# A change to a kernel

A Trainium2 kernel in Tile. Each change is traced through the code before it is run; then its result is given, and at the end why.

## The inputs

From the reference program:

~~~python
D_MODEL = 1024
BATCH = 1
SEQ = 512
DEPTH = 1
CHUNK = 64
CONV_CH = D_MODEL
CONV_WIDTH = 31
SG_WIDTH = D_MODEL
SG_HEADS = 8
SG_HEAD_DIM = SG_WIDTH // SG_HEADS
SG_BLOCK = 128
N_GROUPS = 4
EXPERTS_PER_GROUP = 8
N_EXPERTS = N_GROUPS * EXPERTS_PER_GROUP
TOP_K = 2
D_EXPERT = D_MODEL // 2
EXPERT_BLOCK = 256
IN_COLS = 2 * CONV_CH + 2 * SG_WIDTH + 2 * D_MODEL
EPS = 1e-6
DEPTH_2 = 2
N_META = 16
MIX_WIDTH = D_MODEL
ATTN_WIDTH = MIX_WIDTH // 2
CONV_WIDTH_2 = MIX_WIDTH - ATTN_WIDTH
HEAD_DIM = 64
N_Q_HEADS = ATTN_WIDTH // HEAD_DIM
N_KV_HEADS = 2
GROUP = N_Q_HEADS // N_KV_HEADS
KV_WIDTH = N_KV_HEADS * HEAD_DIM
CONV_GROUPS = 8
CONV_K = 3
WINDOW = 128
BLOCK = 128
LEAD_PAD = BLOCK - N_META
ROPE_THETA = 500000.0
ROT_DIM = HEAD_DIM // 4
D_FF = 4 * D_MODEL
IN_WIDTH = ATTN_WIDTH + 2 * KV_WIDTH + 3 * CONV_WIDTH_2
_drawn_inputs = setup_inputs
def setup_inputs(seed=0):
    out = dict(first_inputs(seed))
    for name, value in second_inputs(seed + 1).items():
        if name != "x":
            out[name + "_2"] = value
    return out
def setup_inputs(seed=0):
    import zlib
    import numpy as np
    out = dict(_drawn_inputs(seed))
    spreads = {}
    factors = {'sg_ln_g': 8.712,
     'b_sg': 18.482,
     'b_router_group': 50.854,
     'b_router_expert': 31.675,
     'sinks_2': 8.0,
     'conv_b': 3.312,
     'conv_ln_g': 5.864,
     'conv_ln_b': 6.898,
     'b_conv_out': 2.813,
     'sg_ln_b': 23.046,
     'b_sg_out': 3.339,
     'b_out': 3.79,
     'norm_ffn_g': 5.009}
    for name, (base, spread) in spreads.items():
        noise = np.random.default_rng([zlib.crc32(name.encode()), seed]).standard_normal(out[name].shape)
        drawn = base * np.exp(spread * noise) if base else spread * noise
        out[name] = __import__('jax').numpy.asarray(drawn.astype(out[name].dtype))
    for name, factor in factors.items():
        out[name] = (out[name] * factor).astype(out[name].dtype)
    return out
~~~

## The kernel

This version passes the check below. Parts that the changes do not touch are left out, as marked.

~~~python
from collections import deque
from contextlib import ExitStack
import numpy as np
import concourse.bacc as _bacc
import concourse.bass as bass
import concourse.tile as tile
from concourse import mybir
from concourse.bass import ds
from concourse.bass_utils import run_bass_kernel_spmd
F32 = mybir.dt.float32
F32R = mybir.dt.float32r
BF16 = mybir.dt.bfloat16
I32 = mybir.dt.int32
AF = mybir.ActivationFunctionType
ALU = mybir.AluOpType
AX = mybir.AxisListType
PSUM = bass.MemoryType.PSUM
D = 1024
KC = 8
T = 512
NT = 4
EPS = 1e-6
TAPS = 31
UNIT = 1024
NE = 32
NSTAT = 2
NHEAVY = 6
KEY = 1024
# ... lines 29 to 42 stand in the diff
CKS = 39
PARTS = 5
COMB = 18
CWAIT = 3
GWAIT = 2
FIRST = 4
NFIN = 2
SQL = 3
ORDER = ("MH",) * 6 + ("MM",)
TURNS = (
    {
        "conv": (4, 12, 15, 16, 24, 24, 2, 4, 8), "mlp": (6, 10, 12, 15, 14, 24, 1, 4, 6),
        "end": (4, 8, 10, 15, 18, 21, 1, 4, 5),
    },
    {
        "conv": (7, 14, 15, 15, 24, 24, 1, 4, 5), "mlp": (4, 8, 11, 11, 18, 20, 1, 4, 5),
        "end": (6, 11, 14, 20, 15, 12, 2, 8, 24),
    },
)
SLOTS = (
    {
        "norm": 40, "rows": 49, "rest": 50, "keys": 54, "q0": 59, "q1": 59, "vrows": 61, "q2": 65, "q3": 70,
        "vtok": 66, "s00": 71, "e00": 74, "s01": 72, "e01": 74, "share0": 76, "f00": 78, "f01": 82, "f02": 79,
        "f03": 87, "v0": 88, "s10": 77, "e10": 77, "s11": 80, "e11": 82, "share1": 88, "f10": 90, "f11": 91,
        "f12": 94, "f13": 93, "v1": 97, "s20": 86, "e20": 88, "s21": 88, "e21": 92, "share2": 94, "f20": 97,
        "f21": 98, "f22": 100, "f23": 102, "v2": 107, "s30": 92, "e30": 93, "s31": 97, "e31": 98, "share3": 102,
        "f30": 111, "f31": 108, "f32": 107, "f33": 111, "v3": 113, "sum0": 101, "stat0": 108, "sum1": 118,
        "spread0": 114, "outs0": 115, "sm0": 74, "em0": 74, "sm1": 76, "em1": 76, "sharem": 77, "fm0": 91, "fm1": 92,
        "vm": 92,
    },
    {
        "norm": 40, "rows": 50, "rest": 54, "keys": 52, "q0": 55, "q1": 62, "vrows": 58, "q2": 63, "q3": 68,
        "vtok": 69, "s00": 69, "e00": 73, "s01": 74, "e01": 74, "share0": 79, "f00": 81, "f01": 83, "f02": 85,
        "f03": 87, "v0": 88, "s10": 77, "e10": 77, "s11": 82, "e11": 84, "share1": 87, "f10": 88, "f11": 91,
        "f12": 93, "f13": 95, "v1": 96, "s20": 83, "e20": 85, "s21": 90, "e21": 90, "share2": 95, "f20": 97,
        "f21": 99, "f22": 101, "f23": 103, "v2": 104, "s30": 93, "e30": 93, "s31": 95, "e31": 98, "share3": 103,
        "f30": 105, "f31": 110, "f32": 107, "f33": 111, "v3": 112, "sum0": 100, "stat0": 106, "sum1": 114,
# ... lines 80 to 86 stand in the diff
    def __init__(self, spec):
        self.at, n = {}, 0
        for name, w in spec:
            self.at[name] = (n, w)
            n += w
        self.n = n
C1 = Cols([
    ("g_mix", 8), ("b_a1", 8), ("b_a2", 8), ("b_u", 8), ("b_ga", 8), ("b_gb", 8),
    ("conv_b", 8), ("cln_g", 8), ("cln_b", 8), ("b_co", 8), ("b_so", 8), ("b_out", 8),
    ("g_ffn", 8), ("g_fin", 8), ("g_sg", 8), ("conv_w", 8 * TAPS),
])
CS = Cols([
    ("ident", 128), ("tri", 128), ("ii", 64), ("eye32", 32), ("iota64", 64), ("iota128", 128), ("iota32", 32),
    ("g4", 4), ("e8", 8), ("sort", 32), ("cap", 32), ("off", 1), ("pid", 1), ("p64", 1), ("p3", 1),
])
C2 = Cols([("pre", 8), ("post", 8), ("mpre", 8), ("mpost", 8), ("ag", 4), ("cg", 4), ("cw", 12)])
class Stream:
    def __init__(self, nc, raw, parts, ahead):
        self.nc, self.raw, self.parts, self.ahead = nc, raw, parts, ahead
        self.todo, self.ready, self.split = deque(), deque(), 0
        self.late, self.loaded, self.lag = deque(), deque(), False
        self.n, self.spare = 0, {}
    def plan(self, *sources):
        self.todo.extend((s, True) for s in sources)
    def plan_raw(self, *sources):
        self.todo.extend((s, False) for s in sources)
    def _emit(self):
        nc = self.nc
        self.load(1)
        w, cut = self.loaded.popleft()
        if not cut:
            self.ready.append((w, None))
            return
        hi = self.parts.tile([128, UNIT], F32R, tag="whi", name="whi")
        lo = self.parts.tile([128, UNIT], F32R, tag="wlo", name="wlo")
        nc.scalar.activation(hi, w, AF.Copy)
        self.late.append((lo, w, hi))
        if not self.lag:
            self.lower()
        self.ready.append((hi, lo))
        self.split += 1
    def lower(self, n=99):
        for _ in range(min(n, len(self.late))):
            lo, w, hi = self.late.popleft()
            self.nc.vector.tensor_tensor(lo, w, hi.bitcast(F32), op=ALU.subtract)
    def begin(self, n, parts):
        src, m = [self.todo.popleft()[0] for _ in range(n)], UNIT // parts
        w = [self.raw.tile([128, UNIT], F32, tag="raw", name="raw") for _ in range(n)]
        for _ in range(n):
            self.ready.append((self.parts.tile([128, UNIT], F32R, tag="whi", name="whi"),
                               self.parts.tile([128, UNIT], F32R, tag="wlo", name="wlo")))
            self.split += 1
        pieces = [(i, slice(j * m, j * m + m)) for j in range(parts) for i in range(n)]
        self.cuts = deque((w[i], self.ready[i], s) for i, s in pieces)
        return [lambda i=i, s=s: self.nc.sync.dma_start(w[i][:, s], src[i][:, s]) for i, s in pieces]
    def cut(self, n):
        for _ in range(n):
            w, (hi, lo), s = self.cuts.popleft()
            self.nc.scalar.activation(hi[:, s], w[:, s], AF.Copy)
            self.nc.vector.tensor_tensor(lo[:, s], w[:, s], hi[:, s].bitcast(F32), op=ALU.subtract)
    def load(self, n):
        while self.todo and len(self.loaded) < n:
            src, cut = self.todo.popleft()
            new = self.spare.get(self.n)
            w = new() if new else self.raw.tile([128, UNIT], F32, tag="raw", name="raw")
            self.n += 1
            s = src() if callable(src) else src
            if isinstance(w, list):
                for i, t in enumerate(w):
                    self.nc.sync.dma_start(t, s[:, i * T:i * T + T])
            else:
                self.nc.sync.dma_start(w, s)
            self.loaded.append((w, cut))
    def take(self):
        if not self.ready:
            self._emit()
        w = self.ready.popleft()[0]
        return w if isinstance(w, list) else [w[:, :T], w[:, T:]]
    def get(self, ahead=None):
        self.prefetch(1 + (self.ahead if ahead is None else ahead))
# ... lines 167 to 170 left out
    def prefetch(self, n):
        while (self.todo or self.loaded) and (not self.ready or self.split < n and len(self.ready) - self.split < 6):
            self._emit()
class Kernel:
# ... lines 175 to 188 left out
    def dense(self, ps, x, w=None, ks=range(KC)):
# ... lines 190 to 220 left out
        self.nc.tensor.matmul(ps, self.ones, diag, start=True, stop=True)
# ... lines 222 to 249 left out
    def bank(self, name, shape=(128, T)):
        return self.ps.tile(list(shape), F32, tag="bank", bufs=8, name=name)
    def block1(self, x1):
        nc, tc, a, ws = self.nc, self.tc, self.a, self.ws
        chunk, bank, col = self.chunk, self.bank, self.col
# ... lines 255 to 279 left out
        held = []
# ... lines 281 to 290 left out
        def fetch(n):
            ws.lag = True
            ws.prefetch(n)
# ... lines 294 to 296 left out
        def products(ps, x, ahead=4):
# ... lines 298 to 304 left out
        with ExitStack() as es:
            rp = es.enter_context(tc.tile_pool(name="rp1", bufs=1, side="right", reuse_waits="tile"))
            def tmp(name, dt=F32):
                return rp.tile([128, T], dt, tag="tmp", bufs=5, name=name)
            def small(name):
                return rp.tile([128, NT], F32, tag="small", bufs=4, name=name)
            act(rp.tile([128, 1], F32, name="soon"), self.eps, AF.Sqrt)
# ... lines 312 to 314 left out
            loads = [lambda c=c: nc.sync.dma_start(x1[c], a["xT"][c]) for c in range(KC)]
            for load in w[:1] + loads[:1] + w[1:2] + loads[1:3] + w[2:3] + loads[3:4] + w[3:] + loads[4:]:
                load()
# ... lines 318 to 320 left out
            for c in range(KC):
# ... lines 322 to 324 left out
                act(hi, x1[c], AF.Copy, scale=col("g_mix", c))
# ... lines 326 to 328 left out
                act(sq[c], x1[c], AF.Square)
                stt(lo, x1[c], col("g_mix", c), hi.bitcast(F32), op0=ALU.mult, op1=ALU.subtract)
                xg.append((hi, lo))
                if c == KC - 1:
                    ws.prefetch(3)
# ... lines 334 to 343 left out
            def rms_rows(diag):
# ... lines 345 to 347 left out
                act(rp.tile([128, 1], F32, name="early"), self.eps, AF.Sigmoid)
                bg.extend((1.3, lambda c=c: normed(c)) for c in range(KC))
                bg.append(first.pop())
            def normed(c):
                n, hl = tmp("xn"), (chunk("xnh", F32R), chunk("xnl", F32R))
                stt(n, x1[c], col("g_mix", c), rsb, op0=ALU.mult, op1=ALU.mult)
# ... lines 354 to 358 left out
            wst = rp.tile([128, 8, 128], F32, name="wst")
            rows = {}
            ones_r = rp.tile([2, 128], F32R, name="ones_r")
            act(ones_r, self.ones[:2], AF.Copy)
            ypad = TAPS - 1
            A, y = [None] * KC, x1
            def padded(name):
                return rp.tile([128, T + ypad], F32, tag="A", bufs=KC, name=name)
# ... lines 367 to 487 left out
            st = rp.tile([128, NT, 2, 6], F32, name="st")
# ... lines 489 to 511 left out
            mv = rp.tile([128, NT, 2], F32, name="mv")
# ... lines 513 to 611 left out
    def mixed(self, x1, mix, rp, rt):
        nc = self.nc
        wr = rp.tile([128, KC, 4 + NE], F32, name="wr")
        nc.sync.dma_start(wr, self.a["wr"])
        self.br, br = rp.tile([128, 4 + NE], F32, name="br"), self.a["br"]
# ... lines 617 to 637 left out
        for c in range(KC):
# ... lines 639 to 643 left out
            nc.vector.scalar_tensor_tensor(x1[c], p, self.col("b_out", c), x[c], op0=ALU.add, op1=ALU.add)
            hg[c] = self.chunk("hg")
            nc.vector.tensor_scalar(hg[c], x1[c], self.col("g_ffn", c), None, op0=ALU.mult)
            if c == 0:
                nc.scalar.activation(acc, x1[c], AF.Square)
            else:
                sq = self.chunk("sq")
                nc.scalar.activation(sq, x1[c], AF.Square)
                nc.vector.tensor_tensor(acc, acc, sq, op=ALU.add)
                tokens(c - 1)
            if c == KC - 2:
                nc.scalar.activation(rp.tile([128, 1], F32, name="warm"), self.eps, AF.Sqrt)
        tokens(KC - 1)
        return acc, tok, pl
    def warm(self, n, bank=None):
# ... lines 659 to 662 left out
    def router(self, acc, tok, pl, rp):
        nc, a = self.nc, self.a
        V, tt = nc.vector, nc.vector.tensor_tensor
        def new(name, *shape, dt=F32, pool=None):
            return (pool or rp).tile([128] + list(shape), dt, name=name)
# ... lines 668 to 715 left out
        A = []
# ... lines 717 to 720 left out
        A = [t.rearrange("p t g e -> p t (g e)") for t in A]
# ... lines 722 to 852 left out
    def places():
# ... lines 854 to 858 left out
        groups = [[[(p, 64 * p, 64) for p in range(NSTAT)]]]
        for pair in ORDER:
            groups.append([left[x].pop(0) for x in pair])
        assert not any(left.values())
        return groups
    def pieces(self, g, b):
        ps = self.groups[g][b]
# ... lines 866 to 868 left out
    def steps(groups):
        out = [("gu", 0, 0, i) for i in range(8)] + [("down", 0, 0, k) for k in range(4)]
        due = []
        for g, blocks in enumerate(groups):
            for b in range(len(blocks) if g else 0):
                tail = g == len(groups) - 1 and b
# ... lines 875 to 881 left out
    def expert_units(self):
# ... lines 883 to 892 left out
        groups = self.groups = self.places()
        steps = [[src(p, j + 8 * (kind == "down")) for p, _, _ in groups[g][b]] for kind, g, b, j in self.steps(groups)]
# ... lines 895 to 910 left out
    def setup(self, g):
        blocks, table = self.groups[g], self.rwp if g else self.rw
# ... lines 913 to 930 left out
    def gather(self, g, *cs):
        blocks, P = self.groups[g], self.onehot[g]
# ... lines 933 to 949 left out
    def gathered(self, g, c):
        n = 128 * len(self.groups[g])
        k = T // n
        return self.xg[g][c // k][:, c % k * n:c % k * n + n]
    def experts(self, x1, rp, rest):
        nc, ws = self.nc, self.ws
        V, mm = nc.vector, nc.tensor.matmul
        groups, xg, onehot = self.groups, self.xg, self.onehot
        wsl, hs, onerow = {}, {}, {}
        first = self.a["w1"].shape[0] - 2 + 12 * NSTAT
        for i in range(EXTRA):
            ws.spare[first + i] = lambda: rp.tile([128, UNIT], F32, tag="y", bufs=6, name="spare")
        def first_weights():
            pw = self.bank("pw")
            for p, o, m in groups[0][0]:
                for t in range(NT):
                    mm(pw[o:o + m, 0:1], onehot[0][t][:, o:o + m].bitcast(F32), self.rw[:, t, NE + p:NE + p + 1],
                       start=t == 0, stop=t == NT - 1)
            wsl[0, 0] = rp.tile([128, 2], F32, tag="wsl", bufs=4, name="wsl")[:, 0:1]
            V.tensor_copy(wsl[0, 0], pw[:, 0:1])
        acc = {}
        def gu(g, b, j):
            if j == 0:
                acc["gu"] = self.bank("gate"), self.bank("up")
            ps = groups[g][b]
            w = [ws.take() if g else self.head.popleft() for _ in ps]
            po = acc["gu"][j % 2]
            for kk in range(2):
                c = 2 * (j // 2) + kk
                x = self.gathered(g, c)[:, b * 128:b * 128 + 128]
                for q, o, m in self.pieces(g, b):
                    mm(po[o:o + m], x[:, o:o + m], w[q][kk], start=c == 0, stop=c == KC - 1)
        def gu_end():
            gs, us = self.chunk("gs"), self.chunk("us")
            nc.scalar.activation(gs, acc["gu"][0], AF.Copy)
            V.tensor_copy(us, acc["gu"][1])
            return gs, us
        def hidden(g, b, gs, us):
            pt = [self.bank("gT"), self.bank("uT")]
            for src, dst in zip((gs, us), pt):
                for f in range(4):
                    s = slice(f * 128, f * 128 + 128)
                    nc.tensor.transpose(dst[:, s], src[:, s], self.ident)
            h = hs[g, b] = self.chunk("hs")
            nc.scalar.activation(h, pt[0], AF.Silu)
            V.tensor_tensor(h, h, pt[1], op=ALU.mult)
        def to_tokens(g, b, final):
            ps = groups[g][b]
            base = rp.tile([128, 1], F32, tag="base", bufs=2, name="base")
            V.tensor_scalar(base, self.cst({1: "pid", 2: "p64", 3: "p3"}[len(ps)]), float(ps[0][0] * KEY), None, op0=ALU.add)
            pt = ws.parts.tile([128, UNIT], F32R, tag="whi", name="PT")[:, :T] if final else self.chunk("PT", F32R)
            if g:
                wt = rp.tile([128, 2], F32, tag="wsl", bufs=4, name="wsl")
                junk = self.chunk("junk")
                for i in range(2):
                    V.scalar_tensor_tensor(junk, self.keyb[i], base, self.wb[i], op0=ALU.is_equal, op1=ALU.mult,
                                           accum_out=wt[:, i:i + 1])
                wsl[g, b] = wt[:, 0:1]
                V.tensor_tensor(wsl[g, b], wt[:, 0:1], wt[:, 1:2], op=ALU.add)
            V.tensor_scalar(pt, self.keyb[0], base, None, op0=ALU.is_equal)
            V.scalar_tensor_tensor(pt, self.keyb[1], base, pt.bitcast(F32), op0=ALU.is_equal, op1=ALU.add)
            return pt
        def down(g, b, k, final):
            ps = groups[g][b]
            if k == 0:
                acc["y"] = [self.bank("y0"), self.bank("y1")]
            py = acc["y"]
            w = [ws.take() if g else self.head.popleft() for _ in ps]
            if final and k == 0:
                ws.load(3 * len(ps) + LOAD)
            for h in range(2):
                for n, (q, o, m) in enumerate(self.pieces(g, b)):
                    i = (h + n) % 2
                    mm(py[i][o:o + m], hs[g, b][:, k * 128 + o:k * 128 + o + m], w[q][i], start=k == 0, stop=k == 3)
        def down_end(g, b, final):
            py = acc["y"]
            ys, wc = [], wsl[g, b]
            if final:
                both = [ws.parts.tile([128, UNIT], F32R, tag=n, name="y") for n in ("whi", "wlo")]
            else:
                both = [rp.tile([128, UNIT], F32R, tag="y", bufs=6, name="y") for _ in range(2)]
            for h in range(2):
                yh, yl = (t[:, h * T:h * T + T] for t in both)
                nc.scalar.activation(yh, py[h], AF.Copy, scale=wc)
                V.scalar_tensor_tensor(yl, py[h], wc, yh.bitcast(F32), op0=ALU.mult, op1=ALU.subtract)
                ys.append((yh, yl))
            return ys
        def combine(batch, c, bank=self.bank):
            pc = bank("pc")
            last = len(batch) - 1
            for n, (ys, pt) in enumerate(batch):
                yh, yl = ys[c // 4]
                s = slice((c % 4) * 128, (c % 4) * 128 + 128)
                mm(pc, yh[:, s], pt, start=n == 0, stop=False)
                mm(pc, yl[:, s], pt, start=False, stop=n == last)
            V.tensor_tensor(x1[c], x1[c], pc, op=ALU.add)
        class Spread:
            def __init__(self):
                self.pieces, self.left, self.credit = deque(), 1, 0.0
            def put(self, pieces, slots, wait):
                self.pieces.extend(pieces)
                self.left, self.credit, self.wait = slots, 0.0, wait
            def slot(self, n=1):
                if self.pieces:
                    self.left -= n
                    self.wait -= n
                    if self.wait < 0:
                        self.credit += n * len(self.pieces) / max(self.left + n, 1)
                        self.run(int(self.credit + 1e-6))
            def run(self, n):
                for _ in range(min(n, len(self.pieces))):
                    self.credit -= 1
                    self.pieces.popleft()()
        gathers, combines = Spread(), Spread()
        def slot(n=1):
            gathers.slot(n)
            combines.slot(n)
        def later(batch):
            if batch:
                combines.run(99)
                batch = [(ys, onerow.pop((g, b), None) or to_tokens(g, b, False)) for ys, g, b in batch]
                combines.put([lambda c=c: (combine(batch, c), combine(batch, c + 1)) for c in range(0, KC, 2)],
                             COMB, CWAIT)
        early, rest = rest
        early = dict(zip((0, 2, 3, 4), early))
        rest = deque(rest)
        batch, prev = [], None
        steps = self.steps(groups)
        for i, (kind, g, b, j) in enumerate(steps):
            if kind == "down":
                final = i >= len(steps) - 4
                if final and j == 0:
                    hidden(*prev)
                if not g and j == 0:
                    gathers.run(1)
                    hidden(*prev)
                    gathers.run(1)
                    prev = None
                if not g and j in (1, 3):
                    gathers.run(1)
                if not g and j == 2:
                    first_weights()
                if g and j == (1 if final else 0):
                    onerow[g, b] = to_tokens(g, b, final)
                down(g, b, j, final)
                if final:
                    combines.run(1 if j < 3 else 0)
                else:
                    slot()
                if j == 3:
# ... lines 1100 to 1107 stand in the diff
                    batch.append((ys, g, b))
                    if len(batch) == 2:
                        later(batch)
                        batch = []
                continue
            if b == 0 and j == (0 if g else 5):
                gathers.run(99)
                if g + 1 < len(groups):
                    self.setup(g + 1)
                    ahead = steps.index(("gu", g + 1, 0, 0)) - i
                    gathers.put([lambda g=g, c=c: self.gather2(g + 1, c) for c in range(KC // 2)], ahead - 1,
                                GWAIT if g else 99)
            gu(g, b, j)
            if j == 1 and prev:
                hidden(*prev)
            if not g and j in early:
                early[j]()
            if g and rest and j > 1:
                rest.popleft()()
            if g == len(groups) - 1 and b and j > 5:
                combines.run(j - 6)
            else:
# ... lines 1130 to 1139 stand in the diff
        tt, ts, stt = V.tensor_tensor, V.tensor_scalar, V.scalar_tensor_tensor
        ctr = rp.tile([128, 1], F32, name="ctr")
        V.memset(ctr, 0.0)
        n = nc.values_load(self.ntot[0:1, 0:1], min_val=0, max_val=NE + 16)
        with tc.For_i(0, n, 1):
            def new(name, *shape, dt=F32):
                return rp.tile([128] + list(shape), dt, name=name)
            d, m, kk = new("od", NE), new("om", NE), new("ok", NE)
            ts(d, self.oov, ctr, -1.0, op0=ALU.subtract, op1=ALU.mult)
            tt(m, self.nov, d, op=ALU.is_gt)
            stt(m, d, 0.0, m, op0=ALU.is_ge, op1=ALU.mult)
            stt(kk, self.cst("iota32"), float(KEY), self.cst("cap"), op0=ALU.mult, op1=ALU.add)
            stt(kk, d, 128.0, kk, op0=ALU.mult, op1=ALU.add)
            key, ef, ei = new("okey", 1), new("oef", 1), new("oei", 1, dt=I32)
            stt(kk, kk, 1.0, m, op0=ALU.mult, op1=ALU.mult, accum_out=key)
            stt(m, m, 1.0, self.eo, op0=ALU.mult, op1=ALU.mult, accum_out=ef)
            V.tensor_copy(ei, ef)
            ts(ctr, ctr, 1.0, None, op0=ALU.add)
            e = nc.sync.value_load(ei[0:1, 0:1], min_val=0, max_val=NE - 1)
            buf = [self.chunk("o") for _ in range(6)]
            io = buf[0][:, :128]
            ts(io, self.cst("iota128"), key, None, op0=ALU.add)
            P, Pw, Pt = buf[1:4]
            for t in range(NT):
                s = slice(t * 128, t * 128 + 128)
                k0, k1 = (self.key[i][:, t:t + 1] for i in range(2))
                w0, w1 = (self.wts[i][:, t:t + 1] for i in range(2))
                ts(P[:, s], io, k0, None, op0=ALU.is_equal)
                stt(P[:, s], io, k1, P[:, s], op0=ALU.is_equal, op1=ALU.add)
                ts(Pw[:, s], io, k0, w0, op0=ALU.is_equal, op1=ALU.mult)
                ts(Pt[:, s], io, k1, w1, op0=ALU.is_equal, op1=ALU.mult)
            tt(Pw, Pw, Pt, op=ALU.add)
            pw = self.bank("pw")
            for t in range(NT):
                mm(pw[:, 0:1], Pw[:, t * 128:t * 128 + 128], self.ones[:, 0:1], start=t == 0, stop=t == NT - 1)
            wc = new("owc", 1)
            V.tensor_copy(wc, pw[:, 0:1])
            xs = []
            for q in range(2):
                p = self.bank("pg")
                for j in range(4):
                    o = p[:, j * 128:j * 128 + 128]
                    for t in range(NT):
                        for i, src in enumerate((self.hh, self.hl)):
                            mm(o, src[t][q][:, j * 128:j * 128 + 128].bitcast(F32), P[:, t * 128:t * 128 + 128],
                               start=t + i == 0, stop=t + i == NT)
                xs.append(buf[4 + q])
                V.tensor_copy(xs[q], p)
            pgu = [self.bank("gate"), self.bank("up")]
            def weights(j, h):
                w = buf[(0, 2, 3)[(2 * j + h) % 3]]
                nc.sync.dma_start(w, self.a["we"][ds(e, 1), j].rearrange("o p n -> (o p) n")[:, h * 512:h * 512 + 512])
                return w
            for j in range(8):
                for h in range(2):
                    c = 2 * (j // 2) + h
                    mm(pgu[j % 2], xs[c // 4][:, (c % 4) * 128:(c % 4) * 128 + 128], weights(j, h),
                       start=c == 0, stop=c == KC - 1)
            gus, pT = [], []
            for i in range(2):
                gus.append(buf[(1, 4)[i]])
                V.tensor_copy(gus[i], pgu[i])
                pT.append(self.bank("oT"))
                for f in range(4):
                    mm(pT[i][:, f * 128:f * 128 + 128], gus[i][:, f * 128:f * 128 + 128], self.ident, start=True, stop=True)
            hid = buf[5]
            nc.scalar.activation(hid, pT[0], AF.Silu)
            tt(hid, hid, pT[1], op=ALU.mult)
            py = [self.bank("y0"), self.bank("y1")]
            for k in range(4):
                for h in range(2):
                    mm(py[h], hid[:, k * 128:k * 128 + 128], weights(8 + k, h), start=k == 0, stop=k == 3)
            base = new("obase", 1)
            ts(base, self.cst("pid"), key, None, op0=ALU.add)
            PT = buf[1]
            ts(PT, self.keyb[0], base, None, op0=ALU.is_equal)
            stt(PT, self.keyb[1], base, PT, op0=ALU.is_equal, op1=ALU.add)
            ys = [buf[4], buf[0]]
            for h in range(2):
                ts(ys[h], py[h], wc, None, op0=ALU.mult)
            for c in range(KC):
                pc = self.bank("pc")
                mm(pc, ys[c // 4][:, (c % 4) * 128:(c % 4) * 128 + 128], PT, start=True, stop=True)
                tt(x1[c], x1[c], pc, op=ALU.add)
# ... lines 1224 to 1260 left out
        u, ps = self.ws.get(), self.pair("p")
# ... lines 1262 to 1275 left out
    def leave(self, x, meta, evac, chain, make, at):
        us, ps = [self.ws.get(2) for _ in range(3)], [self.pair("p") for _ in range(3)]
        makers = [self.Maker(*make(hf)) for hf in range(2)]
        for hf in range(2):
            cols = self.half(meta, hf)
            w = cols.stop - cols.start
            for i in range(3):
# ... lines 1283 to 1293 left out
                if hf and i == 0:
                    self.ws.prefetch(3)
        return makers
    def enter(self, x, meta, chain, makers, evac, at, order=range(KC)):
        us, ps = [self.ws.get(2 - i) for i in range(3)], [self.pair("p") for _ in range(3)]
        for hf in range(2):
            cols = self.half(meta, hf)
            w = cols.stop - cols.start
            def hook(n):
# ... lines 1303 to 1308 left out
                else:
                    makers[1].step()
                    if n == 7:
                        self.ws.prefetch(1)
# ... lines 1313 to 1316 left out
        self.ws.prefetch(2)
# ... lines 1318 to 1408 left out
    def block2(self, h, left, out):
# ... lines 1410 to 1430 left out
        of, op = C1.at["g_fin"][0], C2.at["pre"][0]
# ... lines 1432 to 1451 left out
        def first(c):
# ... lines 1453 to 1469 left out
            if c == KC - 1:
                self.ws.prefetch(2)
        us, ps = [self.ws.get(1 - i) for i in range(2)], [self.pair("p") for _ in range(3)]
# ... lines 1473 to 1480 left out
        self.ws.prefetch(3)
# ... lines 1482 to 1854 left out
    on = (d < 16)[:, None]
# ... lines 1856 to 1939 left out
def body(tc, a):
    nc = tc.nc
    with ExitStack() as es:
# ... lines 1943 to 1948 left out
        k.ws = Stream(nc, raw, parts, 3)
# ... lines 1950 to 1957 left out
        with ExitStack() as e1:
            k.ck = e1.enter_context(tc.tile_pool(name="ck", bufs=1))
            k.ps = e1.enter_context(tc.tile_pool(name="ps", bufs=1, space=PSUM))
            mix = k.block1(x2)
            with tc.tile_pool(name="rs", bufs=1, side="right", reuse_waits="tile") as rs:
                with tc.tile_pool(name="rt", bufs=1, side="right", reuse_waits="tile") as rt:
# ... lines 1964 to 1967 left out
                with tc.tile_pool(name="rp", bufs=1, side="right", reuse_waits="tile") as rp:
                    left = k.experts(x2, rp, rest)
# ... lines 1970 to 1981 left out
~~~

## The check

Each version is built for the chip and then run in the instruction-level simulator with its race detector on. The run must end, and the outputs must be finite and agree with the reference within bounds. A version can fail by a data race, a semaphore race, a deadlock, NaN or inf, wrong values, a read of memory that it has not written, or a refusal by the build. The simulator fills memory that was never written with NaN and refuses most reads of bytes that still belong to an earlier tile. Tile gives a tile its slot at its first write; tiles of one tag take their slots in the order in which the code first writes them, while other ready work may be reordered; a deadlock over slots is found when the kernel is built.

## Change 1, to the kernel above

~~~diff
--- before.py
+++ after.py
@@ -29,14 +29,12 @@
 NLIGHT = 8
 EARLY = 3
 STEP = 0.66
-LOAD = 6
+LOAD = 3
 NCH = 6
 EXTRA = 4
 CX = 3
 RING = 18
 TAIL = 8
-AHEAD = 17
-OVER = 3
 RST = 10
 POS = (1, 3, 4)
 RAW = 8
@@ -80,7 +78,7 @@
         "spread0": 112, "outs0": 113,
     },
 )
-WARM1 = 6
+WARM1 = 4
 WARM2 = 6
 LOWER = 3
 class Cols:
@@ -1100,8 +1098,9 @@
                     if final:
                         combines.run(99)
                         ws.lag = True
-                        ws.prefetch(1)
                     ys = down_end(g, b, final)
+                    if final:
+                        self.overflow(x1, rp)
                     if final:
                         self.warm(WARM1)
                         return [lambda bank, c=c: combine([(ys, onerow[g, b])], c, bank) for c in range(KC)]
@@ -1130,10 +1129,6 @@
                 slot()
             if j == 7:
                 prev = (g, b) + gu_end()
-                if (g, b) == (OVER, len(groups[g]) - 1):
-                    gathers.run(99)
-                    ws.load(AHEAD)
-                    self.overflow(x1, rp)
     def overflow(self, x1, rp):
         nc, tc = self.nc, self.tc
         V, mm = nc.vector, nc.tensor.matmul
~~~

### Trace

1. The hunks, in order.
   - `LOAD` goes from 6 to 3. It is read in `ws.load(3 * len(ps) + LOAD)` and touches tag `raw`.
   - `AHEAD` and `OVER` are deleted.
   - `WARM1` goes from 6 to 4, read in `self.warm(WARM1)`.
   - `ws.prefetch(1)` goes away before the final `down_end`. It touched tags `whi`, `wlo` and `raw`, and the `late` queue.
   - `self.overflow(x1, rp)` is added after the final `down_end`. It touches six `chunk("o")` tiles, tag `bank`, `x1` and small `rp` tiles.
   - The block `gathers.run(99); ws.load(AHEAD); self.overflow(x1, rp)` at group 3, `j == 7`, goes away.

2. Names first. The printed readers of `AHEAD` and `OVER` are exactly the deleted lines. The `ahead` in `Stream` and in `experts` is lower case and separate. Omitted lines cannot be inspected for another reader.

3. Is overflow still emitted exactly once? `final = i >= len(steps) - 4` selects the last four steps. The call stands under `j == 3` and `final`, which is one step. It precedes the `return`, so it is reached.

4. Load count. `ORDER` has seven entries, so the groups are 0 to 7, and group 7 is "MM". If its blocks hold two parts, then at final `k == 0` two units have been taken and the call asks for 3*2 + 3 = 9 loaded units instead of 12. `load` is `while self.todo and len(self.loaded) < n`, so fewer tiles are claimed. Six serve k = 1..3 and up to three wait for the next block. Can a later consumer find nothing? `_emit` begins with `self.load(1)`, so any missing unit is loaded on demand. The order of `todo` is unchanged.

5. Removing `ws.load(AHEAD)`. Could `ws.spare` shift? It is indexed by `self.n`, the ordinal of the load, and not by when the load is made. The spares set in `experts` still belong to ordinals `first` to `first+3`, in the same program order among loads. Expert units of groups 4 and up, apart from the last ones that the final `ws.load` asks for, are now loaded by `take()` through `_emit` and `load(1)`, as for groups before that point. A unit with `cut` false is put in `ready` as `(w, None)`, in order. No index moves.

6. Removing `gathers.run(99)` at the end of group 3. Are the gathers for group 4 still complete? At `b == 0 and j == 0` of each later group, `gathers.run(99)` runs before `gu(g, b, j)` reads `xg[g]`. In group 4 that drains any remainder before `setup(5)`. The `put` that follows extends an empty deque. The read is covered.

7. Removing `ws.prefetch(1)`. It used to take one `whi` and one `wlo` and add a subtraction to `late`. Now `whi` is first written by the final `PT`, then by `y`. The next printed emission is in block 2: `self.ws.get(1 - i)`, which itself calls `prefetch`; the `self.ws.prefetch(2)` under `if c == KC - 1` is in `first` and comes later. `lower` uses `min(n, len(self.late))`, so an empty `late` is harmless. With two units split by the first `get`, tag `whi` then holds PT, one `y` and two weight parts. Before, it held PT, `y`, one unit, and one more added by the same call. The peak claim is not higher. The slot count of `parts` is in omitted lines, but no demand grew.

8. Order of the `x1` updates. `combines.run(99)` emits pending combines before `down_end`. The overflow loop then does `tt(x1[c], x1[c], pc, op=ALU.add)`, and the returned lambdas later do `V.tensor_tensor(x1[c], x1[c], pc, op=ALU.add)` with the last batch. Is any batch lost? The final `ys` goes only into the lambdas. An earlier unpaired `batch` entry would be dropped, but that logic is the same before and after. All are additions to one tile on VectorE, tracked by Tile. The sum differs only in fp32 order.

9. What overflow reads at the new place: `self.hh`, `self.hl`, `self.key`, `self.wts`, `self.keyb`, `self.oov`, `self.nov`, `self.eo`, `self.ntot`. `self.keyb` is read by the final `to_tokens` at `j == 1`, two steps earlier. The `rp` pool is still open, since `left = k.experts(x2, rp, rest)` lies inside its `with`. The pools around it are open as well. Could something rewrite the others between group 3 and the end? The `rest` closures are popped in groups above 0 and their bodies are unseen. Nothing printed assigns these names. This stays a residual risk.

10. Chunk slots, since the sources now live longer. `CKS = 39`. Does keeping `hh` and `hl` through group 7 starve a chunk? The loop indexes `src[t][q]` with t 0..3 and q 0..1, so the two sources are 16 tiles of 512 columns. Gathers for group 7 run during group 6, and if they read the same `hh` and `hl` (gather body omitted), those are live there anyway, beside `xg[6]` and `xg[7]`. Group 7 has no next group to gather, so only `xg[7]` stands beside them. With n = 256 and k = 2, one group's `xg` is 4 tiles. For `xg` alone, group 7 therefore needs about 4 fewer than group 6.

11. The six `o` tiles. At the old place `xg[4]` was complete, `gs` and `us` were pending from `gu_end`, and sources and combine data were live. At the new place the last `hs` has been read by `down`, no `xg` is needed, combines are drained, and the final `PT` and `y` lie in `parts`. Six chunks are easier to get. Does any holder wait on something issued after the loop? The deferred lambdas hold only `whi`, `wlo` and `x1`, none tagged as a chunk or `y`. No slot cycle appears.

12. PSUM. Tag `bank` has 8 slots. `down_end` reads both `py[h]` before the loop. Combine banks are read by their own adds. Inside the loop the largest overlap is `pgu` two plus `oT` two, then `y0` and `y1`, then `pc` in turn, under 8. Apart from `pg` and `oT`, each group has its own bank. In `pg`, each 128-column piece starts with `start=t + i == 0` and finishes its whole sum before the next piece starts. The Trainium skill on PSUM says a later `first_mm` clears bits but not data, so finished pieces survive. This body is unchanged.

13. Loop crossing. `yh`, `yl`, `PT` and at most three raw weights are live across a dynamic loop that does not touch them. Their writers precede the loop's barriers, and the raw DMAs need only slots freed by expert matmuls issued before it. In the loop, `value_load(ei...)` on sync follows `V.tensor_copy(ei, ef)`, and Tile adds the wait. `buf` slots reused by `weights` are tracked as before.

14. `down_end` reads `wsl[g, b]`, written at final `j == 1` by `to_tokens`, before `j == 3`. Tag `wsl` gets no allocation from overflow, which uses `owc`. This closes.

15. Warm-up. Four instead of six calls reduce filler work. The body is omitted, but `warm(self, n, bank=None)` takes a count and its result is unused here.

16. Weighing. Every removal lowers slot demand or is replaced by an on-demand path, and the moved loop keeps its inputs and its place inside `rp`. The riskiest new access is the late read of `hh`, `hl` and the routing tables. It is covered by the pools around `rp`, which are open as well. The remaining doubt is in omitted allocation lines. The forecast is that the version passes.

Verdict before the run: it passes the check (chance of passing: 85 in 100).

### Result

The version passed the check.

## Why change 1 passed

A near version deadlocked:

~~~text
DeadlockException: Deadlock detected!
Tile pw_7301 (needed by I-7241, BassTileLoopBlock from kernel.py::1140) is waiting for a slot of tag 'bank' of pool 'ps' (bufs=8); only 2 of that tag's slots are held (by y0_7099, y1_7100), but this control-flow block can't start until as many are free as its body uses.
If the tiles on a line above must be live at the same time, raise bufs= for their tag or give some of them another tag.
  line 1974, in kernel: with tile.TileContext(nc) as tc:
~~~

From that version to this one:

~~~diff
--- before.py
+++ after.py
@@ -1030,6 +1030,4 @@
                 yh, yl = (t[:, h * T:h * T + T] for t in both)
                 nc.scalar.activation(yh, py[h], AF.Copy, scale=wc)
-                if final and not h:
-                    ws.prefetch(1)
                 V.scalar_tensor_tensor(yl, py[h], wc, yh.bitcast(F32), op0=ALU.mult, op1=ALU.subtract)
                 ys.append((yh, yl))
@@ -1100,7 +1098,8 @@
                     if final:
                         combines.run(99)
-                        self.overflow(x1, rp)
                         ws.lag = True
                     ys = down_end(g, b, final)
+                    if final:
+                        self.overflow(x1, rp)
                     if final:
                         self.warm(WARM1)
~~~

The riskiest point is the place of `self.overflow(x1, rp)` relative to the last output banks. The final `down` leaves `y0` and `y1` in tag `bank`, which has 8 slots. Their last readers are in `down_end`: the `AF.Copy` activation and the `scalar_tensor_tensor` on `py[h]`.

In the near version the `For_i` block was emitted before `ys = down_end(g, b, final)`. The message says that only two slots were held, by `y0_7099` and `y1_7100`, and that the block cannot start until as many slots are free as its body uses. Six free slots were not enough. The body makes 17 bank tiles: `pw`, two `pg`, `gate`, `up`, two `oT`, `y0`, `y1` and eight `pc`. It likely claims all 8 slots. The reads that would free the two banks stood behind the loop, and `tc.manual_schedule()` makes each engine issue its instructions in the order written, so neither could go first.

Here `down_end` precedes the loop, both banks are read out into `yh` and `yl`, and nothing emitted later is needed to free them. `combines.run(99)` has already finished the pending `pc` banks. The deciding rule, whole-block slot demand at entry, comes from the message; the order comes from the code.

In the starting kernel the loop stood after `gu_end()` had read `gate` and `up`. The order of the `down` steps there is in left-out lines, but that kernel passes with the same loop body, so it is inferred that no two `y` banks were pending at that point.

On a chip. No chip run of this version is shown, and a pass in the simulator leaves that open.

The trace in hindsight. The forecast was right. Step 12 decided it with "`down_end` reads both `py[h]` before the loop". Its test of the loop itself, tiles live together "under 8", is not the rule: the block needs its body's slots free at entry, and 6 free did not suffice.

Step 4's premise of two parts per block, and with it "9 loaded units instead of 12", does not hold. `NSTAT` 2 and `NHEAVY` 6 leave 24 experts for the 8 `M` blocks, three each. The call asks for 3*3 + 3 = 12 instead of 15, and nine, not "Six", serve k = 1..3.

Steps 2, 7, 9, 10 and 15 leaned on left-out lines. The pass settles their doubts about names, `parts` slots, late reads and chunk slots for the simulator.

To carry over. When a dynamic Tile loop is moved, list the tiles of each tag it uses that are held at its entry, and compare the free slots with what the whole body claims, not with its peak of live tiles; where they do not suffice, check that enough of the held tiles have their last readers emitted before it.
